# A change to a kernel

A Trainium2 kernel in raw Bass. Each change is traced through the code before it is run; then its result is given, and at the end why.

## The inputs

From the reference program:

~~~python
D_MODEL = 1024
BATCH = 1
SEQ = 512
DEPTH = 1
GDN_HEADS = 8
GDN_HEAD_DIM = 128
GDN_WIDTH = GDN_HEADS * GDN_HEAD_DIM
SSD_HEADS = 16
SSD_HEAD_DIM = 64
SSD_WIDTH = SSD_HEADS * SSD_HEAD_DIM
SSD_GROUPS = 2
SSD_STATE = 128
BC_WIDTH = SSD_GROUPS * SSD_STATE
MIX_WIDTH = GDN_WIDTH + SSD_WIDTH
CONV_K = 7
CHUNK = 64
N_EXPERTS = 16
EXPERT_FF = 512
EC_FACTOR = 2
EPS = 1e-6
DT_MIN = 1e-3
DT_MAX = 0.1
CONV_CH = 3 * GDN_WIDTH + SSD_WIDTH + 2 * BC_WIDTH
GATE_CH = GDN_WIDTH + SSD_WIDTH
SCALAR_CH = 4 * GDN_HEADS + 2 * SSD_HEADS
PROJ_OUT = CONV_CH + GATE_CH + SCALAR_CH
F32 = jnp.float32
DEPTH_2 = 2
HEAD_DIM = 64
MLA_HEADS = 6
MLA_NOPE = 64
MLA_ROPE = 32
MLA_V = 64
MLA_Q_LORA = 256
MLA_KV_LORA = 128
NSA_HEADS = 6
NSA_KV_HEADS = 2
NSA_GROUP = NSA_HEADS // NSA_KV_HEADS
NSA_BRANCHES = 3
CMP_LEN = 32
CMP_STRIDE = 16
CMP_HIDDEN = 128
SEL_LEN = 64
SEL_TOPK = 16
WINDOW = 512
SB_HEADS = 4
D_MIX = MLA_HEADS * MLA_V + NSA_HEADS * HEAD_DIM + SB_HEADS * HEAD_DIM
def setup_inputs(seed=0):
    out = dict(first_inputs(seed))
    for name, value in second_inputs(seed + 1).items():
        if name != "x":
            out[name + "_2"] = value
    return out
def setup_inputs(seed=0):
    import zlib
    import numpy as np
    out = dict(_drawn_inputs(seed))
    spreads = {}
    factors = {'conv_b': 3.464,
     'gdn_norm_w': 4.628,
     'ssd_D': 6.873,
     'ssd_norm_w': 3.528,
     'norm2_w': 3.378,
     'ffn1_norm_2': 4.707,
     'mix_norm_2': 4.656,
     'mla_q_norm_2': 8.0,
     'mla_kv_norm_2': 8.0,
     'nsa_gate_bias_2': 5.224,
     'nsa_cmp_pos_k_2': 8.0,
     'ffn2_norm_2': 5.405,
     'final_norm_2': 8.184,
     'nsa_cmp_pos_v_2': 4.308}
    for name, (base, spread) in spreads.items():
        noise = np.random.default_rng([zlib.crc32(name.encode()), seed]).standard_normal(out[name].shape)
        drawn = base * np.exp(spread * noise) if base else spread * noise
        out[name] = __import__('jax').numpy.asarray(drawn.astype(out[name].dtype))
    for name, factor in factors.items():
        out[name] = (out[name] * factor).astype(out[name].dtype)
    return out
~~~

## The kernel

This version passes the check below. Parts that the changes do not touch are left out, as marked.

~~~python
from contextlib import ExitStack, contextmanager
import concourse.bass as bass
import numpy as np
from concourse import mybir
F32 = mybir.dt.float32
F32R = mybir.dt.float32r
U8 = mybir.dt.uint8
ALU = mybir.AluOpType
ACT = mybir.ActivationFunctionType
AX = mybir.AxisListType.X
P = 128
T = 512
D = 1024
KD = D // P
NT = T // P
SLAB = 2048
SLOTS = 4
# ... lines 18 to 23 left out
NE = 16
EF = 512
CAP = 64
FF = 2816
FT = FF // P
# ... lines 29 to 46 left out
        self.eng, self.sem, self.n = eng, sem, 0
# ... lines 48 to 51 left out
def cut(buf, at, *shape):
    n = int(np.prod(shape))
    flat = buf[:, at:at + n]
    if len(shape) == 1:
        return flat
    names = "abcd"[:len(shape)]
    return flat.rearrange(f"p ({' '.join(names)}) -> p {' '.join(names)}", **dict(zip(names, shape)))
def tok(t):
    return slice(t * P, (t + 1) * P)
def slab_landed(pe, landed, i):
    pe.wait_ge(landed[i % SLOTS], 16 * (i // SLOTS + 1))
def product(pe, out, weights, moving, n=KD):
    for k in range(n):
        ins = pe.matmul(out, weights(k), moving(k), start=(k == 0), stop=(k == n - 1))
    return ins
def columns(m, i, half, width=P):
# ... lines 68 to 75 left out
        def _(act):
            for k in range(tiles):
                if k >= 2:
                    act.wait_ge(summed, k - 1)
                act.activation(sq[:, k % 2, :], src[:, k, :], ACT.Square).then_inc(squared, 1)
            act.wait_ge(mean, 1)
            act.activation(rstd, rstd, ACT.Sqrt).then_inc(rooted, 1)
        @block.tensor
        def _(pe):
            for k in range(tiles):
                pe.wait_ge(squared, k + 1)
                pe.matmul(m.ps[:, 0, :], m.ones, sq[:, k % 2, :], start=(k == 0),
                          stop=(k == tiles - 1)).then_inc(summed, 1)
# ... lines 89 to 98 left out
def ffn_stage(nc, m, name, gain, slabs, scale):
    with ExitStack() as ctx:
# ... lines 101 to 109 left out
        with stage(nc, m, name) as (block, sem):
            landed = sem(2)
            hi_done, split, gated, used, silued, multiplied, hid_hi_done, hidden = sem(8)
# ... lines 113 to 135 left out
            def _(act):
# ... lines 137 to 153 left out
                def up(n, q=None):
# ... lines 155 to 164 left out
                def down(j, q=None):
                    w_part(ups + j + 2, j if q is None else q)
                ups_then_downs(act, up, down, lambda j: down(j, 0), downs - 2)
            @block.vector
            def _(dve):
# ... lines 170 to 184 left out
                def up(n, q=None):
# ... lines 186 to 194 left out
                def down(j, q=None):
                    w_part(ups + j + 2, j if q is None else q)
# ... lines 197 to 202 left out
            def _(pool):
                pool.wait_ge(chain, 1)
                for k in range(KD):
                    if k >= 2:
                        pool.wait_ge(x_done, k - 1)
                    pool.tensor_tensor(tmp[:, k % 2, :], m.resid[:, k, :], rstd, ALU.mult).then_inc(scaled, 1)
            @block.tensor
            def _(pe):
                def parts(out, w, q, x, start, stop):
                    pairs = ((w_hi, x[0]), (w_hi, x[1]), (w_lo, x[0]))
# ... lines 213 to 219 left out
                def up(n, q=None):
# ... lines 221 to 224 left out
                    for part, done in ((0, gated), (1, used)):
                        for k in range(KD):
                            if isinstance(n, int) and n == 0 and part == 0:
                                pe.wait_ge(x_done, k + 1)
                            at = k * 2 * P + part * P
# ... lines 230 to 232 left out
                def down(j, q=None, final=False):
# ... lines 234 to 253 left out
def down_stage(nc, m, name, slabs, first, src, tiles, scale):
    n_slabs = tiles // 2
    with ExitStack() as ctx:
# ... lines 257 to 260 left out
        with stage(nc, m, name) as (block, sem):
            landed = sem(SLOTS)
            hi_done, split, used, banked = sem(4)
            @block.sync
            def _(sp):
                for i in range(n_slabs):
                    if i >= SLOTS:
                        sp.wait_ge(split, 2 * (i - SLOTS + 1))
                    sp.dma_start(m.ring[:, i % SLOTS, :], slabs[first + i]).then_inc(landed[i % SLOTS], 16)
# ... lines 270 to 293 left out
            def _(pe):
                for i in range(n_slabs):
                    q, final = i % 2, i == n_slabs - 1
                    pe.wait_ge(split, 2 * i + 2)
                    for o in range(KD):
                        for r in range(2):
                            at = slice(r * D + o * P, r * D + (o + 1) * P)
# ... lines 301 to 307 left out
def constants():
# ... lines 309 to 316 left out
    def rope(rot, starts, width):
        half = rot // 2
        turn = np.zeros((P, P), np.float32)
# ... lines 320 to 355 left out
        def _(sp):
            sp.dma_start(w, io["w_scal"]).then_inc(loaded, 16)
            sp.dma_start(bias, io["scal_bias"].partition_broadcast(P)).then_inc(loaded, 16)
            sp.dma_start(a_log, io["scal_a_log"].partition_broadcast(P)).then_inc(loaded, 16)
# ... lines 360 to 424 left out
def mixer_tiles(nc, m, name, slabs, group, columns_in, n_conv, n_gate, c, gate, copies):
    tiles = n_conv + n_gate
    with stage(nc, m, name) as (block, sem):
        landed = sem(SLOTS)
        projected, steps, cols_in, gate_read, silued = sem(5)
        @block.sync
        def _(sp):
            sp.dma_start(m.cols, columns_in).then_inc(cols_in, 16)
            for i in range(tiles // 2):
                if i >= SLOTS:
                    sp.wait_ge(projected, 2 * (i - SLOTS + 1))
                sp.dma_start(m.ring[:, i % SLOTS, :], slabs[group * (tiles // 2) + i])\
                    .then_inc(landed[i % SLOTS], 16)
        @block.gpsimd
        def _(pool):
            for dst, src in copies:
                pool.tensor_copy(dst, src)
# ... lines 442 to 451 left out
        def _(dve):
            dve.wait_ge(cols_in, 16)
            done = 0
            for a in range(0, n_conv, 2):
                two = (a, a + 1)
                done = convolve(dve, m, [m.ps[:, n, :] for n in two], [c[:, n, :] for n in two],
# ... lines 458 to 460 left out
        def _(act):
            for n in range(n_conv):
                act.wait_ge(steps, 14 * (n // 2 + 1))
                act.activation(c[:, n, :], c[:, n, :], ACT.Silu)
            for n in range(n_gate):
                act.wait_ge(projected, n_conv + n + 1)
                act.activation(gate[:, n, :], m.ps[:, (n_conv + n) % 8, :], ACT.Silu)
def gdn_pair(nc, m, io, hp):
    w = m.work
    c = cut(w, 0, 6, T)
    gate = cut(w, 6 * T, 2, T)
    at = [8 * T]
# ... lines 473 to 482 left out
    upto, after = (m.upto_f, m.upto_b), (m.after_f, m.after_b)
# ... lines 484 to 490 left out
        def _(act):
            for n in range(4):
                act.activation(sq[:, n, :, :], c[:, n, :].rearrange("p (t i) -> p t i", t=NT), ACT.Square)\
                    .then_inc(squared, 1)
            for n in range(4):
                act.wait_ge(shifted, n + 1)
                act.activation(sq[:, n, :, :], sq[:, n, :, :], ACT.Sqrt).then_inc(rooted, 1)
        @block.tensor
        def _(pe):
            for n in range(4):
                pe.wait_ge(squared, n + 1)
                pe.matmul(m.ps[:, n, :], m.ones, sq[:, n, :, :].rearrange("p t i -> p (t i)"), start=True,
                          stop=True).then_inc(summed, 1)
# ... lines 504 to 518 left out
    with stage(nc, m, "gdn_tokens") as (block, sem):
        turned, laid, rowed, chain, freed, decays, decayed = sem(7)
        @block.gpsimd
        def _(pool):
            for i, (d, hh) in enumerate(chains):
                pool.tensor_tensor(x[:, i, :, :], m.ident.unsqueeze(1).to_broadcast([P, NT, P]),
                                   wide(cur["beta"][:, :, d, hh]), ALU.mult).then_inc(laid, 1)
            for i, (d, hh) in enumerate(chains):
                pool.tensor_tensor(gu[:, i, :, :], upto[d].unsqueeze(1).to_broadcast([P, NT, P]),
                                   wide(cur["g"][:, :, d, hh]), ALU.mult).then_inc(laid, 1)
        @block.tensor
        def _(pe):
            for n in range(4):
                for t in range(NT):
                    ins = pe.transpose(m.ps[:, n, tok(t)], c[:, 2 + n, tok(t)], m.ident)
                ins.then_inc(turned, 1)
# ... lines 535 to 545 left out
        def _(dve):
            by_chunk = lambda bank: m.ps[:, bank, :].rearrange("p (t i) -> p t i", t=NT)
            for i, (d, hh) in enumerate(chains):
                dve.wait_ge(turned, hh + 1)
# ... lines 550 to 553 left out
                dve.wait_ge(turned, 2 + hh + 1)
# ... lines 555 to 568 left out
        def _(act):
            for i in range(4):
                for half, dst in ((0, q_dec), (1, dec)):
                    act.wait_ge(decays, 2 * i + half + 1)
                    act.activation(dst[:, i, :, :].rearrange("p t i -> p (t i)"), m.ps[:, 2 * i + half, :],
                                   ACT.Exp).then_inc(decayed, 1)
# ... lines 575 to 577 left out
        def _(pe):
            for i, (d, hh) in enumerate(chains):
                for bank, rhs in ((i, lambda t: kb[:, i, t, :]), (4 + i, lambda t: c[:, hh, tok(t)])):
                    for t in range(NT):
                        ins = pe.matmul(m.ps[:, bank, tok(t)], c[:, 2 + hh, tok(t)], rhs(t), start=True,
                                        stop=True)
                    ins.then_inc(scored, 1)
# ... lines 585 to 595 left out
        def _(pool):
            for piece in (x, xt):
                for i in range(4):
                    pool.tensor_copy(piece[:, i, :, :], m.ident.unsqueeze(1).to_broadcast([P, NT, P]))
    with stage(nc, m, "gdn_inverse") as (block, sem):
        first, copied, filled, updated = sem(4)
        levels = 7
        @block.tensor
        def _(pe):
            for l in range(levels):
                for i in range(4):
# ... lines 607 to 611 left out
                    ins.then_inc(first, 1)
# ... lines 613 to 623 left out
        def _(act):
            for l in range(levels):
                for i in range(4):
                    act.wait_ge(first, 4 * l + i + 1)
                    act.activation(xp[:, i, :, :].rearrange("p t i -> p (t i)"), m.ps[:, 2 * i, :], ACT.Copy)\
                        .then_inc(copied, 1)
# ... lines 630 to 642 left out
    with stage(nc, m, "gdn_recurrence") as (block, sem):
# ... lines 644 to 685 left out
        def _(act):
# ... lines 687 to 690 left out
            for s in range(NT):
# ... lines 692 to 698 left out
                for d in range(2):
                    t = s if d == 0 else NT - 1 - s
                    act.activation(o[:, 2 * d:2 * d + 2, t, :],
                                   m.ps[:, ob[e], 2 * d * P:(2 * d + 2) * P].rearrange("p (h i) -> p h i", h=2),
                                   ACT.Copy).then_inc(o_read, 1)
# ... lines 704 to 720 left out
    with stage(nc, m, "gdn_out") as (block, sem):
        added, squared, summed, shifted, rooted, chain = sem(6)
        both = [o[:, hh, :, :].rearrange("p t i -> p (t i)") for hh in range(2)]
        back = [o[:, 2 + hh, :, :].rearrange("p t i -> p (t i)") for hh in range(2)]
        @block.scalar
        def _(act):
            for hh in range(2):
                act.wait_ge(added, hh + 1)
                act.activation(back[hh], both[hh], ACT.Square).then_inc(squared, 1)
            for hh in range(2):
                act.wait_ge(shifted, hh + 1)
                act.activation(back[hh], back[hh], ACT.Sqrt).then_inc(rooted, 1)
        @block.tensor
        def _(pe):
            for hh in range(2):
                pe.wait_ge(squared, hh + 1)
                pe.matmul(m.ps[:, hh, :], m.ones, back[hh], start=True, stop=True).then_inc(summed, 1)
        @block.vector
        def _(dve):
            link = Chain(dve, chain)
            for hh in range(2):
                dve.tensor_tensor(both[hh], both[hh], back[hh], ALU.add).then_inc(added, 1)
# ... lines 743 to 752 left out
def ssd_group(nc, m, io, g):
    w = m.work
    c, gate = cut(w, 0, 6, T), cut(w, 6 * T, 4, T)
    at = [10 * T]
# ... lines 757 to 768 left out
    upto, after = (m.upto_f, m.upto_b), (m.after_f, m.after_b)
# ... lines 770 to 775 left out
    with stage(nc, m, "ssd_tokens") as (block, sem):
        turned, crossed = sem(2)
        @block.tensor
        def _(pe):
            for bank, n in enumerate((0, 2, 3, 4, 5)):
                for t in range(NT):
                    ins = pe.transpose(m.ps[:, bank, tok(t)], c[:, n, tok(t)], m.ident)
                ins.then_inc(turned, 1)
# ... lines 784 to 787 left out
        def _(act):
            act.wait_ge(turned, 1)
            act.activation(b_tok.rearrange("p t i -> p (t i)"), m.ps[:, 0, :], ACT.Copy)
        @block.vector
        def _(dve):
            for j in range(4):
                dve.wait_ge(turned, j + 2)
# ... lines 795 to 807 left out
        def _(pe):
            for s in range(NT - 1):
                for d in range(2):
                    t = steps_of(d)[s]
                    pe.matmul(m.ps[:, 2 * s + d, :], b_tok[:, t, :], x_out[:, d, t, :], start=True,
                              stop=True).then_inc(fresh, 1)
# ... lines 814 to 829 left out
    with stage(nc, m, "ssd_heads") as (block, sem):
        laid, decays, decayed, scored, y_done, chain, y_read = sem(7)
# ... lines 832 to 841 left out
        def _(pe):
            for j in range(5):
# ... lines 844 to 855 left out
                if i >= 2:
                    pe.wait_ge(y_read, i - 1)
# ... lines 858 to 873 left out
        def _(act):
            for n in range(16):
                if n >= 8:
                    act.wait_ge(y_done, n // 4 - 1)
                for half, dst in ((0, c_dec), (1, score)):
                    act.wait_ge(decays, 2 * n + half + 1)
# ... lines 880 to 882 left out
        def _(dve):
            link = Chain(dve, chain)
            def out(i):
# ... lines 886 to 888 left out
                ins.then_inc(y_read, 1)
                dve.wait_ge(y_read, i + 1)
# ... lines 891 to 906 left out
        def _(act):
            for i in range(4):
                act.activation(sq[:, i, :], y[:, i, :], ACT.Square).then_inc(squared, 1)
            act.wait_ge(mean, 1)
            act.activation(rstd, rstd, ACT.Sqrt).then_inc(rooted, 1)
        @block.tensor
        def _(pe):
            for i in range(4):
                pe.wait_ge(squared, i + 1)
                ins = pe.matmul(m.ps[:, 0, :], m.ones, sq[:, i, :], start=(i == 0), stop=(i == 3))
            ins.then_inc(summed, 1)
# ... lines 918 to 927 left out
def experts(nc, m, io):
# ... lines 929 to 937 left out
    xs = m.mixed[:, :, :].rearrange("p a b -> p (a b)").rearrange("p (k s) -> p k s", k=KD)
    by_expert = lambda a: a.unsqueeze(2).to_broadcast([P, NT, NE])
    with stage(nc, m, "route") as (block, sem):
        loaded, logits, exped, shifted, normed, turned, placed, back, chain = sem(9)
        @block.sync
        def _(sp):
            sp.dma_start(router, io["w_router"]).then_inc(loaded, 16)
        @block.tensor
        def _(pe):
# ... lines 947 to 954 left out
            ins.then_inc(turned, 1)
# ... lines 956 to 960 left out
        def _(act):
            act.wait_ge(shifted, 1)
            act.activation(affinity, affinity, ACT.Exp).then_inc(exped, 1)
        @block.vector
        def _(dve):
# ... lines 966 to 975 left out
            dve.wait_ge(turned, 1)
# ... lines 977 to 986 left out
    with stage(nc, m, "pick") as (block, sem):
        turned, copied, picked, weighted, gathered, put_done, freed, put_read = sem(8)
        @block.vector
        def _(dve):
# ... lines 991 to 995 left out
            for n in range(16):
                dve.wait_ge(gathered, n + 1)
                k, half = divmod(n, 2)
# ... lines 999 to 1005 left out
        def _(pool):
            for t in range(NT):
                pool.wait_ge(picked, t + 1)
                pool.tensor_tensor(weighed[:, t, :].rearrange("p (e s) -> p e s", e=NE),
                                   pick[:, t, :].rearrange("p (e s) -> p e s", e=NE),
                                   affinity[:, t, :].unsqueeze(2).to_broadcast([P, NE, CAP]),
                                   ALU.mult).then_inc(weighted, 1)
        @block.scalar
        def _(act):
            for n in range(8):
                act.wait_ge(turned, n + 1)
                t, half = divmod(n, 2)
                act.activation(x_tok[:, t, half * T:(half + 1) * T], m.ps[:, n % 4, :], ACT.Copy)\
                    .then_inc(copied, 1)
            for n in range(1, 16, 2):
                act.wait_ge(gathered, n + 1)
                k, half = divmod(n, 2)
                act.activation(xs[:, k, half * T:(half + 1) * T], m.ps[:, 4 + n % 4, :], ACT.Copy)\
                    .then_inc(copied, 1)
            for pair in range(1, NE // 2, 2):
                act.wait_ge(put_done, pair + 1)
                act.activation(put[:, pair, :], m.ps[:, pair % 4, :], ACT.Copy).then_inc(copied, 1)
        @block.tensor
        def _(pe):
            for n in range(8):
                if n >= 4:
                    pe.wait_ge(copied, n - 3)
                t, half = divmod(n, 2)
                for k in range(4):
                    ins = pe.transpose(m.ps[:, n % 4, tok(k)], m.xT[:, 4 * half + k, tok(t)], m.ident)
                ins.then_inc(turned, 1)
            pe.wait_ge(copied, 8)
            pe.wait_ge(picked, NT)
            for n in range(16):
                k, half = divmod(n, 2)
                if n >= 4:
                    pe.wait_ge(freed if n % 2 == 0 else copied, (n - 4) // 2 + 1 + (8 if n % 2 else 0))
                product(pe, m.ps[:, 4 + n % 4, :], lambda t: x_tok[:, t, tok(k)],
                        lambda t: pick[:, t, half * T:(half + 1) * T], NT).then_inc(gathered, 1)
            pe.wait_ge(weighted, NT)
            for pair in range(NE // 2):
                if pair >= 4:
                    pe.wait_ge(put_read if pair % 2 == 0 else copied,
                               (pair - 4) // 2 + 1 + (16 if pair % 2 else 0))
# ... lines 1050 to 1129 stand in the diff
        def _(pe):
            for k in range(KD):
                product(pe, m.ps[:, k, :], lambda pair: y[:, pair, tok(k)], lambda pair: put[:, pair, :],
                        NE // 2).then_inc(done, 1)
        @block.vector
        def _(dve):
            for k in range(KD):
                dve.wait_ge(done, k + 1)
                dve.tensor_tensor(m.resid[:, k, :], m.ps[:, k, :], m.resid[:, k, :], ALU.add)
MLA_H, NSA_H, SB_H = 6, 6, 4
HD = 64
NOPE, ROPE = 64, 32
QK = NOPE + ROPE
NCMP = T // 16 - 1
CMP_LEN = 32
GATES = 3 * NSA_H
C_Q, C_KV, K_PE, N_Q, N_KC, N_KS, N_KW, N_VC, S_Q, S_K, TILES2 = 0, 2, 3, 4, 7, 8, 9, 10, 11, 13, 15
V_SEL, V_WIN, V_SB = 0, 2 * HD, 4 * HD
@contextmanager
def mixer2_memory(nc, m):
    with ExitStack() as ctx:
        def sb(what, *shape):
            return ctx.enter_context(nc.sbuf_tensor(f"mix2_{what}", [P, *shape], F32))
        b = Buffers()
        b.col = m.col
        m.ring = sb("ring", SLOTS, SLAB)
        m.norm_tmp = sb("norm_tmp", 3 * T)
        b.projected = sb("projected", TILES2 * T)
        b.f = cut(b.projected, 0, TILES2, T)
        b.v = sb("values", NT, T)[:, :, :]
# ... lines 1160 to 1162 left out
def heads_memory(nc, m, b):
    with nc.sbuf_tensor("mix2_heads_out", [P, NT * D + 4096], F32) as o, \
            nc.sbuf_tensor("mix2_work", [P, 10752], F32) as w:
# ... lines 1166 to 1169 left out
        b.hidden, b.tmp = cut(w, 2272, 4 * NCMP), cut(w, 2400, 4 * NCMP)
# ... lines 1171 to 1181 left out
def project2(nc, m, b, slabs):
    n_slabs = 10
    x = m.ring[:, 2:4, :].rearrange("p s n -> p (s n)").rearrange("p (k t) -> p k t", k=KD)
    with ExitStack() as ctx:
# ... lines 1186 to 1189 left out
        with stage(nc, m, "mix_project") as (block, sem):
            landed = sem(2)
            x_hi_done, x_done, hi_done, split, projected, read_v, read_a = sem(7)
            @block.sync
            def _(sp):
                for i in range(n_slabs):
                    if i >= 2:
                        sp.wait_ge(split, i - 1)
                    sp.dma_start(m.ring[:, i % 2, :], slabs[i]).then_inc(landed[i % 2], 16)
            @block.tensor
            def _(pe):
                xs = lambda k, at=slice(0, T): (x_hi[:, k, at], x_lo[:, k, at])
# ... lines 1202 to 1204 left out
                for n in range(TILES2 + 1):
                    i, at = n // 2, n % 2 * P
# ... lines 1207 to 1229 left out
            def _(act):
                def hi_part(i):
                    act.wait_ge(landed[i % 2], 16 * (i // 2 + 1))
                    if i >= 2:
                        act.wait_ge(projected, 2 * (i - 1))
                    act.activation(w_hi[:, i % 2, :], m.ring[:, i % 2, :], ACT.Copy).then_inc(hi_done, 1)
                hi_part(0)
                for k in range(KD):
                    act.activation(x_hi[:, k, :], x[:, k, :], ACT.Copy).then_inc(x_hi_done, 1)
                hi_part(1)
                for i in range(n_slabs - 2):
                    n = 2 * i + 1
                    if n < TILES2:
                        act.wait_ge(projected, n + 1)
                        act.activation(b.f[:, n, :], m.ps[:, n % 4, :], ACT.Copy).then_inc(read_a, 1)
# ... lines 1245 to 1274 left out
def rope_stage(nc, m, name, tiles, tmp, after=None):
    with stage(nc, m, name) as (block, sem):
        turned, read, scaled, chain, done, swapped = sem(6)
        @block.tensor
        def _(pe):
            for n, (x, turn, _, _) in enumerate(tiles):
                if n >= 4:
                    pe.wait_ge(read, n - 3)
                rows = x.shape[0]
                pe.matmul(m.ps[0:rows, n % 4, :], turn[0:rows, 0:rows], x, start=True, stop=True)\
                    .then_inc(turned, 1)
        @block.gpsimd
        def _(pool):
            for n, (x, _, cos, _) in enumerate(tiles):
                pool.wait_ge(turned, n + 1)
                pool.tensor_tensor(x, x, cos[0:x.shape[0]], ALU.mult).then_inc(scaled, 1)
        @block.vector
        def _(dve):
            for n, (x, _, _, sin) in enumerate(tiles):
                rows = x.shape[0]
                dve.wait_ge(turned, n + 1)
# ... lines 1296 to 1299 left out
                dve.tensor_tensor(x, x, tmp[0:rows, n % 2, :], ALU.add).then_inc(done, 1)
        if after:
            @block.sync
            def _(sp):
                sp.wait_ge(done, len(tiles))
                for dst, src in after:
                    sp.dma_start(dst, src).then_inc(swapped, 16)
                sp.wait_ge(swapped, 16 * len(after))
def mla_project(nc, m, b, slabs):
    with stage(nc, m, "mla_project") as (block, sem):
        ring = m.ring[:, 0, :]
        landed, projected, read_v, read_a = sem(4)
# ... lines 1312 to 1314 left out
        def _(sp):
            sp.dma_start(m.ring[:, 0, :], slabs[10]).then_inc(landed, 16)
        @block.tensor
        def _(pe):
            pe.wait_ge(landed, 16)
# ... lines 1320 to 1343 left out
        def _(act):
            for h in range(MLA_H):
                act.wait_ge(projected, 2 * h + 2)
                act.activation(b.k[0:NOPE, h, :], m.ps[0:NOPE, (2 * h + 1) % 4, :], ACT.Copy).then_inc(read_a, 1)
        @block.gpsimd
        def _(pool):
            for h in range(MLA_H):
                pool.tensor_copy(b.k[NOPE:QK, h, :], b.f[NOPE:QK, K_PE, :])
def compress(nc, m, b, slabs):
    with stage(nc, m, "compress") as (block, sem):
        landed = sem(4)
        blocks_in, hidden_done, cleared, cubed, tanhed, ready, small_done, chain = sem(8)
        @block.sync
        def _(sp):
            for i in range(4):
                sp.dma_start(m.ring[:, i, :], slabs[11 + i]).then_inc(landed[i], 16)
        @block.gpsimd
        def _(pool):
            for n in range(2):
                for g in range(2):
                    pool.memset(b.blocks[g * HD:(g + 1) * HD, n, :, (1 - g) * NCMP:(2 - g) * NCMP], 0.0)\
                        .then_inc(cleared, 1)
        @block.vector
        def _(dve):
            link = Chain(dve, chain)
            for n, (tile, pos) in enumerate(((N_KC, "pos_k"), (N_VC, "pos_v"))):
                x = b.f[:, tile, :].rearrange("p (n l) -> p l n", l=16)
                for g in range(2):
                    rows, at = slice(g * HD, (g + 1) * HD), slice(g * NCMP, (g + 1) * NCMP)
# ... lines 1373 to 1378 left out
            hid, tmp = b.hidden, b.tmp
# ... lines 1380 to 1382 left out
            dve.tensor_tensor(tmp, tmp, hid, ALU.mult).then_inc(cubed, 1)
            dve.wait_ge(tanhed, 1)
            link(dve.tensor_scalar(tmp, tmp, 0.5, 0.5, ALU.mult, ALU.add))
            dve.tensor_tensor(hid, hid, tmp, ALU.mult).then_inc(ready, 1)
# ... lines 1387 to 1390 left out
        def _(act):
            act.wait_ge(cubed, 1)
            act.activation(b.tmp, b.tmp, ACT.Tanh, scale=0.7978845608028654).then_inc(tanhed, 1)
        @block.tensor
        def _(pe):
            for n in range(2):
                pe.wait_ge(blocks_in, 4 * n + 4)
                pe.wait_ge(cleared, 2 * n + 2)
                for l in range(CMP_LEN):
                    if l % 16 == 0:
                        pe.wait_ge(landed[2 * n + l // 16], 16)
# ... lines 1402 to 1406 left out
            hid = b.hidden.rearrange("p (n c) -> p n c", n=4)
# ... lines 1408 to 1414 left out
def attention_items(m, b):
# ... lines 1416 to 1422 left out
    for h in range(NSA_H):
        g, rows = h // 3, slice(h % 2 * HD, h % 2 * HD + HD)
        for i in range(NT):
            q = b.f[rows, N_Q + h // 2, tok(i)]
            out = b.o[:, i, (MLA_H + h) * HD:(MLA_H + h + 1) * HD]
            gate = lambda n: b.gates[:, i, 3 * h + n:3 * h + n + 1]
# ... lines 1429 to 1439 left out
def attention(nc, m, b):
    items = attention_items(m, b)
    with stage(nc, m, "attention") as (block, sem):
        scored, maxed, exped, turned, copied, summed, out_done, chain = sem(8)
        n_items = len(items)
        @block.tensor
        def _(pe):
            for step in range(n_items + 3):
# ... lines 1448 to 1455 left out
                if 0 <= n < n_items:
# ... lines 1457 to 1464 left out
                    ins.then_inc(turned, 1)
# ... lines 1466 to 1477 left out
        def _(act):
            for step in range(n_items + 2):
                n = step
                if n < n_items:
                    it = items[n]
                    act.wait_ge(maxed, n + 1)
                    if n >= 4:
                        act.wait_ge(turned, n - 3)
# ... lines 1486 to 1491 left out
                if 0 <= n < n_items:
                    it = items[n]
                    act.wait_ge(turned, n + 1)
                    if n >= 2:
                        act.wait_ge(summed, n - 1)
                    rows, width = min(P, it["width"]), P * len(it["v"])
                    act.activation(b.prob_t[0:rows, n % 2, 0:width], m.ps[0:rows, 4 + n % 2, 0:width],
                                   ACT.Copy).then_inc(copied, 1)
        @block.vector
        def _(dve):
# ... lines 1502 to 1511 left out
            for n in range(n_items + 3):
# ... lines 1513 to 1515 left out
                if it:
                    at, mask = it["mask"]
# ... lines 1518 to 1532 left out
                        by_done = marked(dve.tensor_tensor(old_stats[:, 3:4], old_stats[:, 3:4], old["gate"],
                                                           ALU.mult))
# ... lines 1535 to 1550 left out
def stick_breaking(nc, m, b, pair):
# ... lines 1552 to 1562 left out
    with stage(nc, m, f"sticks_{pair}") as (block, sem):
        scored, absed, logged, rem_done, suffixed, added, exped, masked, summed, chain, scaled, mins = sem(12)
        @block.tensor
        def _(pe):
            for e, t in units:
                rows = slice(e * HD, (e + 1) * HD)
# ... lines 1569 to 1588 left out
        def _(act):
            for n, (e, t) in enumerate(units):
                act.wait_ge(scored, n + 1)
                act.activation(rem(e, t), bank(e, t), ACT.Copy, scale=scale).then_inc(scaled, 1)
# ... lines 1593 to 1605 left out
        def _(dve):
# ... lines 1607 to 1624 left out
            for e in range(2):
                dve.wait_ge(summed, e + 1)
                at = (MLA_H + NSA_H + 2 * pair + e) * HD
                dve.tensor_copy(b.o[:, :, at:at + HD],
                                m.ps[:, NT * e, 0:NT * HD].rearrange("p (t n) -> p t n", t=NT))
def turn_stage(nc, m, name, src, dst):
    with stage(nc, m, name) as (block, sem):
        turned = sem()
        @block.tensor
        def _(pe):
            for k in range(KD):
                for t in range(NT):
                    ins = pe.transpose(m.ps[:, k, tok(t)], src[:, t, tok(k)], m.ident)
                ins.then_inc(turned, 1)
        @block.vector
        def _(dve):
            for k in range(0, KD, 2):
                dve.wait_ge(turned, k + 1)
                dve.tensor_copy(dst[:, k, :], m.ps[:, k, :])
        @block.scalar
        def _(act):
            for k in range(1, KD, 2):
                act.wait_ge(turned, k + 1)
                act.activation(dst[:, k, :], m.ps[:, k, :], ACT.Copy)
def mixer2(nc, m, io, l):
    slabs = io["w_mix2"][l]
    with mixer2_memory(nc, m) as b:
# ... lines 1652 to 1654 left out
        with nc.sbuf_tensor("mix2_turned", [P, KD, T], F32) as turned:
# ... lines 1656 to 1674 left out
def layer(nc, m, io, l):
    with stage(nc, m, "layer_in") as (block, sem):
        loaded = sem()
        @block.sync
        def _(sp):
            sp.dma_start(m.layer_cols, io["layer_cols"][l]).then_inc(loaded, 16)
            sp.dma_start(m.gate_bias, io["gate_bias"][l].partition_broadcast(P)).then_inc(loaded, 16)
            sp.wait_ge(loaded, 32)
# ... lines 1683 to 1685 left out
def memory(nc, ctx):
# ... lines 1687 to 1690 left out
    m.ps = ctx.enter_context(nc.psum_tensor("psum", [P, 8, T], F32))
    m.resid = sb("resid", KD, T)
    floats, _ = constants()
    m.const = sb("const", sum(v.shape[1] for v in floats.values()))
    at = 0
# ... lines 1696 to 1699 left out
    m.ident, m.ones, m.causal = view["ident"], view["ones"], view["causal"]
# ... lines 1701 to 1705 left out
    m.gains, at = {}, 0
# ... lines 1707 to 1711 left out
    m.col, at = {}, 0
# ... lines 1713 to 1717 left out
def mixer_memory(nc, m, name, first=False):
# ... lines 1719 to 1722 left out
        m.ring_flat = sb("ring", SLOTS * SLAB)
        m.ring = m.ring_flat[:, :].rearrange("p (s n) -> p s n", s=SLOTS)
# ... lines 1725 to 1744 left out
def work_memory(nc, m, name, width=41 * T):
    with nc.sbuf_tensor(f"{name}_work", [P, width], F32) as m.work:
# ... lines 1747 to 1749 left out
def as_columns(v):
    return np.ascontiguousarray(np.asarray(v).reshape(-1, P).T)
def column_slabs(w, width=256):
    n = w.shape[1] // width
    k = w.shape[0] // P
    return np.ascontiguousarray(w.reshape(k, P, n, width).transpose(2, 1, 0, 3).reshape(n, P, k * width))
def row_slabs(w, rows=2):
    n = w.shape[0] // (rows * P)
    return np.ascontiguousarray(w.reshape(n, rows, P, w.shape[1]).transpose(0, 2, 1, 3).reshape(n, P, -1))
def layout_first(a):
    w_in = a["w_in"][0]
    conv = np.concatenate([a["conv_w"][0], a["conv_b"]], 0)
    q, k, v, xs, b, c = np.split(np.arange(3 * D + D + 512), [D, 2 * D, 3 * D, 4 * D, 4 * D + 256])
    gate, z = 4608 + np.arange(D), 4608 + D + np.arange(D)
    s = 6656
    scal = np.concatenate([s + np.arange(16), s + 16 + np.arange(8), s + 32 + np.arange(16),
                           s + 24 + np.arange(8), s + 48 + np.arange(16)])
    two = lambda x, g: x[g * 256:(g + 1) * 256]
    gdn = [np.concatenate([two(q, g), two(k, g), two(v, g), two(gate, g)]) for g in range(4)]
    ssd = [np.concatenate([b[g * P:(g + 1) * P], c[g * P:(g + 1) * P], xs[g * 512:(g + 1) * 512],
                           z[g * 512:(g + 1) * 512]]) for g in range(2)]
    def conv_cols(cols):
        return conv[:, cols[:6 * P]].reshape(8, 6, P).transpose(2, 1, 0).reshape(P, 48)
    gdn_cols = np.zeros((4, P, 64), np.float32)
    ssd_cols = np.zeros((2, P, 64), np.float32)
    for g in range(4):
        gdn_cols[g, :, :48] = conv_cols(gdn[g])
    for g in range(2):
        ssd_cols[g, :, :48] = conv_cols(ssd[g])
        ssd_cols[g, :, 48:52] = np.repeat(a["ssd_D"][0, 8 * g:8 * g + 8], 64).reshape(4, P).T
        ssd_cols[g, :, 52:56] = as_columns(a["ssd_norm_w"][0, 512 * g:512 * g + 512])
    ga, gb, sa, sb_ = a["gdn_A_log"][0], a["gdn_dt_bias"][0], a["ssd_A_log"][0], a["ssd_dt_bias"][0]
    return {
        "w_gdn": column_slabs(w_in[:, np.concatenate(gdn)]),
        "w_ssd": column_slabs(w_in[:, np.concatenate(ssd)]),
        "w_scal": np.ascontiguousarray(w_in[:, scal].reshape(KD, P, 64).transpose(1, 0, 2)),
        "scal_bias": np.concatenate([np.zeros(16, np.float32), gb[0], sb_[0], gb[1], sb_[1]]),
        "scal_a_log": np.concatenate([ga[0], sa[0], ga[1], sa[1]]),
        "gdn_cols": gdn_cols, "ssd_cols": ssd_cols,
        "w_out_1": row_slabs(a["w_out"][0]),
        "gains": np.concatenate([as_columns(a["norm1_w"][0]), as_columns(a["norm2_w"][0]),
                                 as_columns(a["final_norm_w"]), as_columns(a["gdn_norm_w"][0]),
                                 as_columns(a["final_norm_2"])], 1),
# ... lines 1793 to 1803 stand in the diff
        "w_experts": expert_slabs(a["w_gate"][0], a["w_up"][0], a["w_down"][0]),
    }
def ffn_slabs(gate, up, down):
    k = D // P
    both = np.stack([gate.reshape(k, P, FT, P), up.reshape(k, P, FT, P)], 3)
    return np.concatenate([both.transpose(2, 1, 0, 3, 4).reshape(FT, P, SLAB), row_slabs(down)])
def layout_second(a):
    mix, cols = [], []
    z = lambda *s: np.zeros(s, np.float32)
    for l in range(LAYERS):
        w = a["w_in_2"][l]
        part = dict(zip(("c_q", "c_kv", "k_pe", "q", "kc", "vc", "ks", "vs", "kw", "vw", "gate", "sq", "sk", "sv"),
                        np.split(w, np.cumsum([256, 128, 32, 384, 128, 128, 128, 128, 128, 128, 18, 256, 256]), 1)))
        k_pe = np.concatenate([z(D, NOPE), part["k_pe"], z(D, P - QK)], 1)
        gate = np.concatenate([part["gate"], z(D, P - GATES)], 1)
        tiles = np.concatenate([part["c_q"], part["c_kv"], k_pe, part["q"], part["kc"], part["ks"], part["kw"],
                                part["vc"], part["sq"], part["sk"], gate], 1)
        by_token = np.concatenate([part["vs"], part["vw"], part["sv"]], 1)
        by_token = by_token.reshape(2, 4, P, T).transpose(0, 2, 1, 3).reshape(2, P, SLAB)
        uq = a["mla_w_uq_2"][l].reshape(2, P, MLA_H * QK).transpose(1, 0, 2).reshape(P, -1)
        mla = np.concatenate([uq, a["mla_w_ukv_2"][l], z(P, SLAB - 1920)], 1)[None]
        cmp = []
        for n in ("k", "v"):
            w1 = a[f"nsa_cmp_w1_{n}_2"][l].reshape(2, 16, HD, P).transpose(0, 2, 1, 3).reshape(2, HD, SLAB)
            cmp.append(np.concatenate([w1, w1], 1))
        mix.append(np.concatenate([column_slabs(tiles), by_token, mla, *cmp, row_slabs(a["w_out_2"][l])]))
        twice = lambda x: np.concatenate([x.T, x.T], 0)
        cols.append(np.concatenate([
            as_columns(a["ffn1_norm_2"][l]), as_columns(a["mix_norm_2"][l]), as_columns(a["ffn2_norm_2"][l]),
# ... lines 1833 to 1835 left out
    return {
        "w_ffn1": np.stack([ffn_slabs(a["ffn1_w_gate_2"][l], a["ffn1_w_up_2"][l], a["ffn1_w_down_2"][l])
                            for l in range(LAYERS)]),
        "w_ffn2": np.stack([ffn_slabs(a["ffn2_w_gate_2"][l], a["ffn2_w_up_2"][l], a["ffn2_w_down_2"][l])
                            for l in range(LAYERS)]),
        "w_mix2": np.stack(mix), "layer_cols": np.stack(cols), "gate_bias": a["nsa_gate_bias_2"],
# ... lines 1842 to 1845 left out
def start_stage(nc, m, io):
    x = cut(m.work, 0, NT, D)
    mask_in = cut(m.work, NT * D, m.masks.shape[1])
    with stage(nc, m, "start") as (block, sem):
        x_in, const_in, turned, turned_b = sem(4)
        @block.sync
        def _(sp):
            sp.dma_start(m.const[:, :], io["const_f"]).then_inc(const_in, 16)
            sp.dma_start(x, io["x_in"].rearrange("(t p) d -> p t d", p=P)).then_inc(x_in, 16)
            sp.dma_start(mask_in, io["level_masks"]).then_inc(const_in, 16)
            sp.dma_start(m.gain_buf[:, :], io["gains"]).then_inc(const_in, 16)
            sp.wait_ge(const_in, 48)
        @block.tensor
        def _(pe):
            pe.wait_ge(const_in, 48)
            pe.wait_ge(x_in, 16)
            for k in range(KD):
                for t in range(NT):
                    ins = pe.transpose(m.ps[:, k, tok(t)], x[:, t, tok(k)], m.ident)
                ins.then_inc(turned, 1)
        @block.gpsimd
        def _(pool):
            pool.wait_ge(const_in, 48)
            pool.tensor_copy(m.masks[:, :], mask_in)
        @block.vector
        def _(dve):
            for k in range(0, KD, 2):
                dve.wait_ge(turned, k + 1)
                dve.tensor_copy(m.resid[:, k, :], m.ps[:, k, :])
        @block.scalar
        def _(act):
            for k in range(1, KD, 2):
                act.wait_ge(turned, k + 1)
                act.activation(m.resid[:, k, :], m.ps[:, k, :], ACT.Copy)
def end_stage(nc, m, out):
    by_token = cut(m.work, 0, NT, D)
    with stage(nc, m, "end") as (block, sem):
        turned, copied_v, copied_a, stored = sem(4)
        @block.tensor
        def _(pe):
            for n in range(2 * NT):
                t, half = divmod(n, 2)
                for k in range(4):
                    ins = pe.transpose(m.ps[:, n, tok(k)], m.resid[:, 4 * half + k, tok(t)], m.ident)
                ins.then_inc(turned, 1)
        @block.vector
        def _(dve):
            for t in range(NT):
                dve.wait_ge(turned, 2 * t + 1)
                dve.tensor_copy(by_token[:, t, 0:T], m.ps[:, 2 * t, :]).then_inc(copied_v, 1)
        @block.scalar
        def _(act):
            for t in range(NT):
                act.wait_ge(turned, 2 * t + 2)
                act.activation(by_token[:, t, T:D], m.ps[:, 2 * t + 1, :], ACT.Copy).then_inc(copied_a, 1)
        @block.sync
        def _(sp):
            for t in range(NT):
                sp.wait_ge(copied_v, t + 1)
                sp.wait_ge(copied_a, t + 1)
                sp.dma_start(out[t * P:(t + 1) * P, :], by_token[:, t, :]).then_inc(stored, 16)
            sp.wait_ge(stored, 16 * NT)
# ... lines 1908 to 1932 left out
def kernel(**inputs):
# ... lines 1934 to 1937 left out
    io = {n: nc.dram_tensor(n, v.shape, mybir.dt.from_np(v.dtype), kind="ExternalInput").ap()
          for n, v in arrays.items()}
    io["out"] = nc.dram_tensor("out", (T, D), F32, kind="ExternalOutput").ap()
# ... lines 1941 to 1943 left out
~~~

## The check

Each version is built for the chip and then run in the instruction-level simulator with its race detector on. The run must end, and the outputs must be finite and agree with the reference within bounds. A version can fail by a data race, a semaphore race, a deadlock, NaN or inf, wrong values, a read of memory that it has not written, or a refusal by the build. The simulator fills memory that was never written with NaN and refuses most reads of bytes that still belong to an earlier tile.

## Change 1, to the kernel above

~~~diff
--- before.py
+++ after.py
@@ -1050,80 +1050,99 @@
                 for t in range(NT):
                     ins = pe.transpose(m.ps[:, pair % 4, tok(t)], weighed[:, t, tok(pair)], m.ident)
                 ins.then_inc(put_done, 1)
-    hid, silu = cut(w, 16384, 2, 4 * CAP), cut(w, 16384 + 512, 2, 4 * CAP)
+    hid, silu, hid_t = (cut(w, 16384 + 2 * T * n, 2, T) for n in range(3))
     y = cut(w, 0, NE // 2, D)
     spare = m.xT[:, :, :].rearrange("p k t -> p (k t)")
-    ring = [m.ring[:, s, :] for s in range(SLOTS)] + [spare[:, s * SLAB:(s + 1) * SLAB] for s in range(2)]
+    ring = [m.ring[:, s, :] for s in range(SLOTS)] + [spare[:, s * SLAB:(s + 1) * SLAB] for s in range(2)] + \
+           [cut(w, 8192 + s * SLAB, SLAB) for s in range(2)]
     slots = len(ring)
+    pairs = NE // 2
     with stage(nc, m, "experts") as (block, sem):
         landed = sem(slots)
-        slabs_done, silued, hidden, y_read = sem(4)
-        def repeat(eng, body):
-            body(0, True)
-            with eng.Fori(1, NE // 2) as i:
-                body(i, False)
+        used, silued, hidden, turned, turned_read, y_read = sem(6)
+        gate_done = lambda i: 6 * i + 2 - 2 * (i > 0)
+        up_done = lambda i: gate_done(i) + 2
+        down_done = lambda i: up_done(i + 1) + 2 if i + 1 < pairs else 6 * pairs
         @block.sync
         def _(sp):
-            def body(i, first):
-                for s in range(12):
-                    if not first or s >= slots:
-                        sp.wait_ge(slabs_done, 12 * i + s - slots + 1)
-                    sp.dma_start(ring[s % slots], io["w_experts"][12 * i + s]).then_inc(landed[s % slots], 16)
-            repeat(sp, body)
-        @block.tensor
-        def _(pe):
-            def slab(i, s):
-                pe.wait_ge(landed[s % slots], 16 * (12 // slots) * i + 16 * (s // slots + 1))
-            def weights(s, k, f):
-                return ring[s % slots].rearrange("p (k n) -> p k n", k=KD)[:, k, f * P:(f + 1) * P]
-            def body(i, first):
-                for e in range(2):
-                    if not first:
-                        pe.wait_ge(hidden, 2 * i - 1 + e)
-                    for s in range(4):
-                        slab(i, 4 * e + s)
+            for n in range(12 * pairs):
+                if n >= slots:
+                    sp.wait_ge(used, (n - slots) // 2 + 1)
+                sp.dma_start(ring[n % slots], io["w_experts"][n]).then_inc(landed[n % slots], 16)
+        @block.tensor
+        def _(pe):
+            def slab(n):
+                pe.wait_ge(landed[n % slots], 16 * (n // slots + 1))
+                return ring[n % slots]
+            def gate_or_up(i, part):
+                for s in range(2):
+                    at = 2 * (gate_done(i) - 2) + 4 * part + 2 * s
+                    both = [slab(at + e).rearrange("p (k n) -> p k n", k=4) for e in range(2)]
+                    for k in range(4):
+                        for e in range(2):
+                            ins = pe.matmul(m.ps[e * CAP:(e + 1) * CAP, 2 * (i % 2) + part, :],
+                                            xs[:, 4 * s + k, (2 * i + e) * CAP:(2 * i + e + 1) * CAP], both[e][:, k, :],
+                                            start=(s == 0 and k == 0), stop=(s == 1 and k == 3))
+                    ins.then_inc(used, 1)
+            def turn(i):
+                pe.wait_ge(hidden, i + 1)
+                if i:
+                    pe.wait_ge(turned_read, i)
+                for f in range(NT):
+                    ins = pe.transpose(m.ps[:, 4, tok(f)], hid[:, i % 2, tok(f)], m.ident)
+                ins.then_inc(turned, 1)
+            def down(i):
+                pe.wait_ge(turned_read, i + 1)
+                if i:
+                    pe.wait_ge(y_read, i)
+                for s in range(2):
+                    at = 2 * (down_done(i) - 2) + 2 * s
+                    both = [slab(at + e).rearrange("p (r n) -> p r n", r=2) for e in range(2)]
+                    for r in range(2):
+                        f = 2 * s + r
                         for half in range(2):
-                            f = 2 * (s % 2) + half
-                            ins = product(pe, m.ps[:, 2 * e + s // 2, f * CAP:(f + 1) * CAP],
-                                          lambda k: weights(4 * e + s, k, half),
-                                          lambda k: xs[:, k, bass.ds((2 * i + e) * CAP, CAP)])
-                        ins.then_inc(slabs_done, 1)
-                if not first:
-                    pe.wait_ge(y_read, 2 * i)
-                for e in range(2):
-                    pe.wait_ge(hidden, 2 * i + e + 1)
-                    for s in range(2):
-                        slab(i, 8 + 2 * e + s)
-                        rows = ring[(8 + 2 * e + s) % slots].rearrange("p (r n) -> p r n", r=2)
-                        for r in range(2):
-                            f = 2 * s + r
-                            for half in range(2):
-                                ins = pe.matmul(m.ps[e * CAP:(e + 1) * CAP, 4 + half, :],
-                                                hid[:, e, f * CAP:(f + 1) * CAP],
-                                                rows[:, r, half * T:(half + 1) * T], start=(f == 0),
-                                                stop=(f == 3))
-                        ins.then_inc(slabs_done, 1)
-            repeat(pe, body)
-        @block.scalar
-        def _(act):
-            def body(i, first):
-                for e in range(2):
-                    act.wait_ge(slabs_done, 12 * i + 4 * e + 2)
-                    act.activation(silu[:, e, :], m.ps[:, 2 * e, 0:4 * CAP], ACT.Silu).then_inc(silued, 1)
-                act.wait_ge(slabs_done, 12 * i + 12)
+                            for e in range(2):
+                                ins = pe.matmul(m.ps[e * CAP:(e + 1) * CAP, 5 + half, :],
+                                                hid_t[:, i % 2, f * P + e * CAP:f * P + (e + 1) * CAP],
+                                                both[e][:, r, half * T:(half + 1) * T], start=(f == 0), stop=(f == 3))
+                    ins.then_inc(used, 1)
+            for i in range(pairs + 1):
+                if i < pairs:
+                    if i >= 2:
+                        pe.wait_ge(hidden, i - 1)
+                    gate_or_up(i, 0)
+                if i:
+                    turn(i - 1)
+                if i < pairs:
+                    gate_or_up(i, 1)
+                if i:
+                    down(i - 1)
+        @block.scalar
+        def _(act):
+            def put_out(i):
+                act.wait_ge(used, down_done(i))
                 for half in range(2):
-                    act.activation(y[:, i, half * T:(half + 1) * T], m.ps[:, 4 + half, :], ACT.Copy)\
-                        .then_inc(y_read, 1)
-            repeat(act, body)
-        @block.vector
-        def _(dve):
-            def body(i, first):
-                for e in range(2):
-                    dve.wait_ge(slabs_done, 12 * i + 4 * e + 4)
-                    dve.wait_ge(silued, 2 * i + e + 1)
-                    dve.tensor_tensor(hid[:, e, :], silu[:, e, :], m.ps[:, 2 * e + 1, 0:4 * CAP], ALU.mult)\
-                        .then_inc(hidden, 1)
-            repeat(dve, body)
+                    ins = act.activation(y[:, i, half * T:(half + 1) * T], m.ps[:, 5 + half, :], ACT.Copy)
+                ins.then_inc(y_read, 1)
+            for i in range(pairs):
+                act.wait_ge(used, gate_done(i))
+                if i >= 2:
+                    act.wait_ge(hidden, i - 1)
+                act.activation(silu[:, i % 2, :], m.ps[:, 2 * (i % 2), :], ACT.Silu).then_inc(silued, 1)
+                if i:
+                    put_out(i - 1)
+            put_out(pairs - 1)
+        @block.vector
+        def _(dve):
+            for i in range(pairs):
+                if i >= 2:
+                    dve.wait_ge(turned, i - 1)
+                dve.wait_ge(silued, i + 1)
+                dve.wait_ge(used, up_done(i))
+                dve.tensor_tensor(hid[:, i % 2, :], silu[:, i % 2, :], m.ps[:, 2 * (i % 2) + 1, :], ALU.mult)\
+                    .then_inc(hidden, 1)
+                dve.wait_ge(turned, i + 1)
+                dve.tensor_copy(hid_t[:, i % 2, :], m.ps[:, 4, :]).then_inc(turned_read, 1)
     with stage(nc, m, "scatter") as (block, sem):
         done, chain = sem(2)
         @block.tensor
@@ -1793,11 +1812,11 @@
     }
 def expert_slabs(gate, up, down):
     e = gate.shape[0]
-    g, u = (np.stack([column_slabs(x[i]) for i in range(e)]) for x in (gate, up))
-    d = np.stack([row_slabs(down[i]) for i in range(e)])
-    g, u, d = (x.reshape(e // 2, 2, 2, P, SLAB) for x in (g, u, d))
-    order = [g[:, 0], u[:, 0], g[:, 1], u[:, 1], d[:, 0], d[:, 1]]
-    return np.ascontiguousarray(np.stack(order, 1).reshape(e * 6, P, SLAB))
+    g, u = (x.reshape(e, 2, 4, P, EF).transpose(0, 1, 3, 2, 4).reshape(e // 2, 2, 2, P, SLAB) for x in (gate, up))
+    d = np.stack([row_slabs(down[i]) for i in range(e)]).reshape(e // 2, 2, 2, P, SLAB)
+    g, u, d = (x.transpose(0, 2, 1, 3, 4).reshape(e // 2, 4, P, SLAB) for x in (g, u, d))
+    order = [x for i in range(e // 2) for x in (g[i], u[i], *([d[i - 1]] if i else []))] + [d[e // 2 - 1]]
+    return np.ascontiguousarray(np.concatenate(order, 0))
 def layout_experts(a):
     return {
         "w_router": np.ascontiguousarray(a["w_router"][0].reshape(KD, P, NE).transpose(1, 0, 2)),
~~~

### Trace

1. The diff, in order.
- `hid, silu, hid_t` become three `[P, 2, T]` buffers at `w` floats 16384, 17408 and 18432, ending at 19456. `y` stays at 0..8192.
- `ring` gains two slabs in `w` at 8192 and 10240, so `slots` goes from 6 to 8.
- Semaphores become 8 `landed` plus `used, silued, hidden, turned, turned_read, y_read`. The `Fori` loops become Python loops.
- SP issues 96 slab loads in one sequence.
- PE runs gate/up with tokens stationary (banks 0..3), a transpose of `hid` (bank 4), and down (banks 5, 6).
- ACT runs Silu, then the `y` evacuation. DVE runs the product, then the copy to `hid_t`.
- `expert_slabs` reorders the DRAM slabs.

2. Slab contents. `x.reshape(e, 2, 4, P, EF).transpose(0, 1, 3, 2, 4)` gives, per expert and half s, `[P, 4*512]`, which is SLAB = 2048. The later `transpose(0, 2, 1, 3, 4)` makes the index inside a pair 2s+e. PE reads `slab(at + e)` with `at` advanced by `2 * s`, split as `"p (k n) -> p k n", k=4`, against `xs[:, 4 * s + k, ...]`. Row (4s+k)*128+p matches on both sides. For down, `row_slabs` gives `[2, P, 2*1024]` per expert, and `f = 2 * s + r` names the same 128 rows. Agreement.

3. Slab positions. `order` yields g0 0-3, u0 4-7, g1 8-11, u1 12-15, d0 16-19, g2 20-23, u2 24-27, d1 28-31, and finally d7 92-95. `gate_done` gives 2, 6, 12 and, for i=7, 42. `at` for gate is 0, 8, 20, 80; up adds 4. `down_done(0)` = 8+2 = 10, so `at` = 16. `down_done(1)` = 16, at 28. `down_done(6)` = 46, at 88. `down_done(7)` = 48, at 92. The PE loop runs g0 u0 | g1 turn0 u1 d0 | g2 turn1 u2 d1 | ... | turn7 d7, so the consumption order equals the DRAM order, and each half-step gives one `used` for two slabs: 48 in all.

4. Can a load overwrite a slab still in use? n=8 waits `used` >= 1, which slabs 0 and 1 give; n=9 waits 1; n=10 waits 2; n=95 waits 87//2+1 = 44, and slab 87 (the last of u7) is in step 44. The increment sits on the last matmul of both experts, and the Trainium skill's TensorE page states that matmuls start and complete in program order. Closed.

5. Can a `landed` wait be met by another load's increments? Slot 0 receives slab 0, then slab 8 only after `used` >= 1, which PE gives after it waited for 16 on slot 0. Slab 8 is awaited with 32. At most one load per semaphore is in flight, and the last target is 16*12 = 192. Closed.

6. Gate/up operands. lhsT is `[128, 64]`, rhs `[128, 512]`, out `m.ps[e*64:(e+1)*64, bank, :]`, 64 partitions by one bank. Two groups, e=0 and e=1, are open together in one bank: does the start flag of e=1 erase the state of e=0? Expert 0 covers quadrants 0-1, expert 1 quadrants 2-3. The Trainium skill's PSUM page has `first_mm` clear only the bank times the written quadrants, and calls groups in different quadrants independent. Each group has one start (s=0, k=0) and eight terms. They are column tiles, not row tiles, so the row-tile collision warning does not apply. The same holds for down in banks 5 and 6, four terms f=0..3 each.

7. Values through the transpose. `hid[:, i%2, :]` is `[e*64+slot, ff]`. Bank 4 `tok(f)` receives `[ff in block f, e*64+slot]`, and `hid_t[:, i % 2, f * P + e * CAP:...]` picks the 64 slots of expert e. Output rows of `y` are e*64+slot, which matches `put` built from `weighed[:, t, tok(pair)]`. DVE's product has one PSUM input and one SBUF input; legal.

8. PSUM reuse, banks 0..3. Gate 2 writes bank 0. Readers were Silu 0 (ACT) and up 0's product reading bank 1 (DVE). PE waits `hidden` >= 1; DVE had waited `silued` >= 1 before that product, so both readers are finished. For i=7: `hidden` >= 6 covers pair 5, same parity. Pair 6 uses the other banks. Closed.

9. Bank 4: turn(i) waits `turned_read` >= i, the copy of i-1. DVE copies after `turned` >= i+1. Closed. Banks 5 and 6: down(i) waits `y_read` >= i. `y_read` is now raised only by the second activation of `put_out`. Is the first, which reads bank 5, covered? The skill's TensorE and PSUM pages call the ScalarE queue strict FIFO, and the second activation, of the same size, is behind it with its increment on completion. The skill does not spell out a completion-order rule for ACT as it does for matmuls, so this carries slight residual risk, with 512 elements of a second read between.

10. SBUF reuse.
- `silu[i%2]`: ACT waits `hidden` >= i-1, so product i-2 has read it.
- `hid[i%2]`: DVE waits `turned` >= i-1, so turn(i-2) has read it.
- `hid_t[i%2]`: no direct wait on down(i-2). The copy waits `turned` >= i+1, and turn(i) follows down(i-1) and down(i-2) on PE; matmul completion order closes it. For i=2: down(0) runs in loop trip 1, turn(2) in trip 3.
- First reads: `hid_t` is fully written by the copy, which `turned_read` >= i+1 guards before down(i).

11. Deadlock? Trip i of PE waits at turn(i-1) for `hidden` >= i. DVE needs `silued` i, up of i-1 (trip i-1) and its own copy i-2 (turn(i-2), trip i-1). ACT reaches Silu i-1 after `put_out(i-3)`, needing down(i-3) from trip i-2. down(i-1) needs `y_read` >= i-1, that is `put_out(i-2)`, which ACT reaches straight after Silu i-1 and which needs down(i-2) from trip i-1. Final trip i=8: turn7 needs Silu 7; down7 needs `y_read` 7 from `put_out(6)`, inside ACT's trip 7. SP: g1 needs slabs 8-11, released by `used` 1 and 2 from g0. Every dependence points backwards.

12. Space and live data. The new top is 19456 floats; `work_memory` defaults to `41 * T` = 20992. The width at the experts call and lines 929 to 937, which place `put`, are left out. `put` is 8*512 = 4096 floats and must survive to "scatter"; the ring now takes 8192..12288. `put` cannot be in 0..8192, since `y` overwrites that in the passing code; 12288..16384 is free for it and 8192..12288 would be fatal. `x_tok`, `pick`, `weighed`, `put` are 4096 floats each, sixteen thousand in all, ending exactly at 16384 where `hid` starts; `weighed` is last read in "pick". The printed lines show no conflict. `spare` still takes both halves of `xT`, 4096 floats.

13. Weighing. Indices, layout, counts and reuse all close. The riskiest new access is the interleaved two-expert accumulation in one bank, closed by the quadrant split `e * CAP:(e + 1) * CAP`; next is `hid_t` reuse, closed by `dve.wait_ge(turned, i + 1)`. The residue is the unseen place of `put` and the single `y_read` increment. The forecast is a pass.

Verdict before the run: it passes the check (chance of passing: 86 in 100).

### Result

The version passed the check. It also gave the right result on a Trainium2 chip.

## Why change 1 passed

A near version deadlocked:

~~~text
DeadlockException: Deadlock detected!
simulate(): machine quiescent with 9 timeline(s) still parked — deadlock:
  Core 0: PE waits for SP, SP waits for ACT, ACT waits for PE.
  The program has branches, so an instruction said to be still to come may never run.
  Core 0: PE is stuck at I-3988 (EventSemaphore, just before kernel.py:1084): signal_0 (Sem100) is 32 and must be >= 48. SP I-3761 (DMACopy, kernel.py:1073) would add 16, but SP is stuck at it; 205 more instructions would add to it.
[cut]
~~~

From that version to this one:

~~~diff
--- before.py
+++ after.py
@@ -1068,7 +1068,5 @@
             for n in range(12 * pairs):
                 if n >= slots:
-                    i, part = divmod(n - slots, 12)
-                    done = (gate_done(i) - 1, gate_done(i), up_done(i) - 1, up_done(i), down_done(i) - 1, down_done(i))
-                    sp.wait_ge(used, done[part // 2])
+                    sp.wait_ge(used, (n - slots) // 2 + 1)
                 sp.dma_start(ring[n % slots], io["w_experts"][n]).then_inc(landed[n % slots], 16)
         @block.tensor
@@ -1079,5 +1077,6 @@
             def gate_or_up(i, part):
                 for s in range(2):
-                    both = [slab(12 * i + 4 * part + 2 * s + e).rearrange("p (k n) -> p k n", k=4) for e in range(2)]
+                    at = 2 * (gate_done(i) - 2) + 4 * part + 2 * s
+                    both = [slab(at + e).rearrange("p (k n) -> p k n", k=4) for e in range(2)]
                     for k in range(4):
                         for e in range(2):
@@ -1098,5 +1097,6 @@
                     pe.wait_ge(y_read, i)
                 for s in range(2):
-                    both = [slab(12 * i + 8 + 2 * s + e).rearrange("p (r n) -> p r n", r=2) for e in range(2)]
+                    at = 2 * (down_done(i) - 2) + 2 * s
+                    both = [slab(at + e).rearrange("p (r n) -> p r n", r=2) for e in range(2)]
                     for r in range(2):
                         f = 2 * s + r
@@ -1815,6 +1815,7 @@
     g, u = (x.reshape(e, 2, 4, P, EF).transpose(0, 1, 3, 2, 4).reshape(e // 2, 2, 2, P, SLAB) for x in (gate, up))
     d = np.stack([row_slabs(down[i]) for i in range(e)]).reshape(e // 2, 2, 2, P, SLAB)
-    both = [x.transpose(0, 2, 1, 3, 4).reshape(e // 2, 4, P, SLAB) for x in (g, u, d)]
-    return np.ascontiguousarray(np.concatenate(both, 1).reshape(e * 6, P, SLAB))
+    g, u, d = (x.transpose(0, 2, 1, 3, 4).reshape(e // 2, 4, P, SLAB) for x in (g, u, d))
+    order = [x for i in range(e // 2) for x in (g[i], u[i], *([d[i - 1]] if i else []))] + [d[e // 2 - 1]]
+    return np.ascontiguousarray(np.concatenate(order, 0))
 def layout_experts(a):
     return {
~~~

The easiest place to break is the slab order against the order in which PE frees slots. PE runs gate 0, up 0, gate 1, up 1, down 0. `order = [x for i in range(e // 2) for x in (g[i], u[i], *([d[i - 1]] if i else []))]` lays the slabs out in that order, so `(n - slots) // 2 + 1` always names a half-step ahead of the slab's own use.

The near version kept g, u, d of each pair together, 12 slabs per pair. There u1 begins at slab 16, in slot 0, and PE waits for 16 * (16 // 8 + 1) = 48. Slabs 0 and 8 had given 32, exactly the message's values. Slab 16 reuses the slot of slab 8, the first of d0, so SP waits `used` >= `down_done(i) - 1` = 9. PE stands at 6 after gate 1, and down 0 comes after up 1: a cycle. Now slab 16 belongs to d0 and waits for `used` >= 5, which gate 1 gives.

The message says SP waits for ACT. The printed lines have SP waiting on `used`, raised only by PE; ACT would be parked in `put_out(0)` at `used` >= 10. That label stays unexplained. The rule comes from the code: loads issued in order through a ring must not need a slot whose release follows their own use.

The trace in hindsight. Steps 3 and 4 decided it together: the positions 0, 8, 20, 80 for gates and 16, 28, 88, 92 for downs recount, and so do the waits 1, 1, 2 and 44. Step 11 tried SP only for slabs 8 to 11; slab 16, where the near version stopped, rests on step 3's order. Step 12 rested on left-out lines for the place of `put` and the width of the work buffer, and the pass settles both in the simulator. Step 9's doubt about the single `y_read` increment brought no race report; on the chip only a right result is known.

To carry over. When a ring of slots is fed by one in-order loader and the consumer's order is interleaved across iterations, check for each load that the release it waits for comes before the consumer's own wait for that load; here the repair met that by making the stored slab order, which is also the order of the loads, equal to the order of use.
